# A change to a kernel

A Trainium2 kernel in raw Bass. Each change is traced through the code before it is run; then its result is given, and at the end why.

## The inputs

From the reference program:

~~~python
D_MODEL = 1024
BATCH = 1
SEQ = 256
DEPTH = 2
N_META = 16
D_RNN = D_MODEL
LRU_HEADS = 16
LRU_HEAD_DIM = D_RNN // LRU_HEADS
CONV_A = 4
LRU_C = 8.0
D_CONV = D_MODEL
CONV_B = 3
N_GROUPS = 4
EXPERTS_PER_GROUP = 8
N_EXPERTS = N_GROUPS * EXPERTS_PER_GROUP
TOP_K = 2
D_EXPERT = D_MODEL // 2
BLK = 128
N_MIXERS = 2
N_A_LAYERS = (DEPTH + 1) // 2
N_B_LAYERS = DEPTH // 2
ALPHA = (2.0 * DEPTH) ** 0.25
BETA = (8.0 * DEPTH) ** -0.25
LN_EPS = 1e-5
SSM_GROUP = 16
N_GROUPS_2 = D_MODEL // SSM_GROUP
SSM_STATE = 64
DT_MIN = 1e-3
DT_MAX = 1e-1
N_HEADS = 8
QK_NOPE = 128
QK_ROPE = 64
V_HEAD = 128
Q_LORA = 384
KV_LORA = 256
ROPE_THETA = 10000.0
Q_BLOCK = 128
SM_SCALE = (QK_NOPE + QK_ROPE) ** -0.5
NEG_INF = -1e30
D_FF = 4 * D_MODEL
N_A_LAYERS_2 = DEPTH // 2
N_B_LAYERS_2 = DEPTH - N_A_LAYERS_2
DN_ALPHA = (2 * DEPTH) ** 0.25
DN_BETA = (8 * DEPTH) ** -0.25
RMS_EPS = 1e-6
_drawn_inputs = setup_inputs
def setup_inputs(seed=0):
    out = dict(first_inputs(seed))
    for name, value in second_inputs(seed + 1).items():
        if name != "x":
            out[name + "_2"] = value
    return out
def setup_inputs(seed=0):
    import zlib
    import numpy as np
    out = dict(_drawn_inputs(seed))
    spreads = {}
    factors = {'lru_conv_b': 3.752,
     'lru_b_a': 8.0,
     'lru_b_i': 8.0,
     'moe_b_group': 8.0,
     'moe_b_expert': 7.02,
     'ssm_lam_re_2': 64.0,
     'ssm_lam_im_2': 45.768,
     'ssm_log_dt_2': 46.848,
     'ssm_b_re_2': 63.936,
     'ssm_b_im_2': 64.0,
     'ssm_c_re_2': 64.0,
     'ssm_c_im_2': 64.0,
     'kv_norm_g_2': 8.0,
     'q_norm_g_2': 8.0}
    for name, (base, spread) in spreads.items():
        noise = np.random.default_rng([zlib.crc32(name.encode()), seed]).standard_normal(out[name].shape)
        drawn = base * np.exp(spread * noise) if base else spread * noise
        out[name] = __import__('jax').numpy.asarray(drawn.astype(out[name].dtype))
    for name, factor in factors.items():
        out[name] = (out[name] * factor).astype(out[name].dtype)
    return out
~~~

## The kernel

This version passes the check below. Parts that the changes do not touch are left out, as marked.

~~~python
from contextlib import ExitStack
import math
import numpy as np
import concourse.bass as bass
from concourse import mybir
F32 = mybir.dt.float32
I32 = mybir.dt.int32
U32 = mybir.dt.uint32
ALU = mybir.AluOpType
ACT = mybir.ActivationFunctionType
AX = mybir.AxisListType
P = 128
# ... lines 13 to 15 left out
SEQ = 256
# ... lines 17 to 33 left out
SC_BANKS = ((4, 5, 2), (3, 6, 7))
# ... lines 35 to 37 left out
HEADS, NOPE, ROPE, VH = 8, 128, 64, 128
QL, KVL = 384, 256
SM_SCALE = (NOPE + ROPE) ** -0.5
# ... lines 41 to 48 left out
def first_and_second_block(nc, a, out):
    rot_dram = nc.dram_tensor("s5_rotations", [4, P, SLOT], F32).ap()
    ctx = ExitStack()
    with ctx:
# ... lines 53 to 84 left out
        share("act_constants", [("lam_exp", 1), ("p_dt", 1), ("p_tanh", 1), ("p_sin", 4), ("s5_ncre", 1), ("a_tab", 3),
                                ("latent_rms", 2), ("ckvT", 1), ("cqT_a", 2), ("cqT", 1)])
        share("pe_constants", [("par_turned", 1), ("s5_coef_turned", 1), ("s5_bb_turned", 2), ("ckv_turned", 1),
                               ("cq_turned", 1), ("qr_turned", 2), ("kr_turned", 1)])
# ... lines 89 to 92 left out
        share("projected_2", [("lru_gated", 8), ("sc_v", 8), ("s5_bu", ST), ("scores", 2 * HEADS)])
        share("projected_3", [("sc_bg", 8), ("s5_summed", ST), ("weighed", HEADS)])
        sems = {}
        def S(name):
            name = shared.get(name, name)
            if name not in sems:
                sems[name] = nc.alloc_semaphore(name)
            return sems[name]
        def nth(name, count):
            return S(name), base.get(name, 0) + count
        ring = sb("ring", [P, NSLOT, SLOT])
        work = sb("work", [P, 16384])
# ... lines 105 to 109 left out
        ident = sb("ident", [P, P])
        ones = sb("ones", [P, P])
        before = sb("before", [P, P])
# ... lines 113 to 121 left out
        eps_t = sb("eps_t", [P, 3])
# ... lines 123 to 131 left out
        ps = ctx.enter_context(nc.psum_tensor("ps", [P, 8, 512], F32))
# ... lines 133 to 147 left out
        def cols(w, c0, n):
            return w[:, c0:c0 + n].rearrange("(k p) n -> p k n", p=P)
        def rows(w, r0, n):
            return w[r0:r0 + n, :].rearrange("(k p) n -> p k n", p=P)
        plan = []
        def add(name, source, over):
            plan.append((name, source, over))
        lw, lo = a["lru_w_in"][0], a["lru_w_out"][0]
        for i, (n, c0) in enumerate((("lru_x0", D), ("lru_x1", D + 512), ("lru_y0", 0), ("lru_y1", 512))):
            add(n, cols(lw, c0, 512), ("lru_proj", 4 * i + 4))
        def add_rows(prefix, w, pieces, stage, blocks):
            for j in range(pieces):
                over = (f"{stage}_mixed", blocks) if j == pieces - 1 else (f"{stage}_piece", j + 1)
                add(f"{prefix}{j}", rows(w, 512 * j, 512), over)
        add_rows("lru_out", lo, 2, "mix0", 3)
        add("experts0", None, None)
        sw, so = a["sc_w_in"][0], a["sc_w_out"][0]
        for hf in range(2):
            for n, c0 in (("cg", D), ("v", 2 * D), ("bg", 0)):
                add(f"sc_{n}{hf}", cols(sw, c0 + 512 * hf, 512), (f"sc_{n}", 4 * hf + 4))
        add_rows("sc_out", so, 2, "mix1", 2)
        add("experts1", None, None)
        for t in range(4):
            add(f"s5_rot{t}", rot_dram[t], ("s5_summed", 8 * t + 8))
        gw, go = a["ssm_w_glu_2"][0], a["ssm_w_out_2"][0]
        for hf in range(2):
            add(f"glu_v{hf}", cols(gw, 512 * hf, 512), ("glu_proj", 4 * hf + 4))
            add(f"glu_g{hf}", cols(gw, D + 512 * hf, 512), ("glu_proj", 4 * hf + 4))
        add_rows("s5_out", go, 2, "s5", 2)
        def add_mlp(layer):
            for j in range(8):
                add(f"ff1_{layer}_{j}", cols(a["w_ff1_2"][layer], 512 * j, 512), (f"ff_proj{layer}", 4 * j + 4))
            add_rows(f"ff2_{layer}_", a["w_ff2_2"][layer], 8, f"mlp{layer}", 2)
        add_mlp(0)
        add("kv_a", cols(a["kv_w_a_2"], 0, KVL + ROPE), ("latent", 3))
# ... lines 183 to 189 stand in the diff
        expert_at = {}
        turns = [0] * NSLOT
        holder = [None] * NSLOT
        free_when = {}
        for name, _, over in plan:
            if name.startswith("experts"):
                six = [(at + j) % NSLOT for j in range(6)]
                order = []
                for b in range(2):
                    s = six[3 * b:3 * b + 3]
                    if s[0] + 1 == s[1]:
                        order.append((("gate", s[0]), ("up", s[1]), ("down", s[2])))
                    else:
                        order.append((("down", s[0]), ("gate", s[1]), ("up", s[2])))
                expert_at[name] = (order, list(turns))
                free_when[name] = list(holder)
                turns = [t + NE // 2 for t in turns]
                for b in range(2):
                    for kind, s in order[b]:
                        holder[s] = (("down" if kind == "down" else "gate_up") + name[-1], NE - 1 + b)
            else:
                s = at % NSLOT
                place[name], turn[name] = s, turns[s]
                free_when[name], holder[s] = holder[s], over
                turns[s] += 1
                at += 1
        def slot_wait(eng, name):
            eng.wait_ge(loaded[place[name]], 16 * (turn[name] + 1))
        def slot_view(name, k, n):
            return ring[:, place[name], 0:k * n].rearrange("p (k n) -> p k n", k=k)
        def region(start, *shape):
# ... lines 221 to 269 left out
        qnT = region(0, HEADS, SEQ)
        knT = region(2048, HEADS, SEQ)
        val = region(4096, 2, HEADS * VH)
        qrT = region(6144, HEADS // 2, SEQ)
        krT = region(7168, SEQ)
        oT = region(7424, HEADS, SEQ)
        ckv = region(9472, 2, KVL + ROPE)
        cq = region(10112, 2, QL)
        ckvT = region(10880, KVL // P, SEQ)
        cqT = region(11392, QL // P, SEQ)
        cos_t = region(12160, 2, ROPE // 2)
        sin_t = region(12224, 2, ROPE // 2)
        ang = region(12288, 2, ROPE // 2)
        angk = region(12352, 2, ROPE // 2)
        qr_in = region(12416, HEADS, ROPE)
        qr_rot = region(12928, HEADS, ROPE)
        prob = [region(13568 + 256 * b, SEQ) for b in range(2)] + [region(12416 + 256 * b, SEQ) for b in range(2)]
        probT = [region(14080 + 256 * b, 2, P) for b in range(2)]
        sq_sum = region(14592, 64)
        rope_u = region(14656, 512)
        pos_i = sb("pos_i", [P, 2], I32)
        pos_f = sb("pos_f", [P, 2])
        inv_f = region(15168, ROPE // 2)
        g_kv = region(15200, KVL)
        g_q = region(15456, QL)
        qr_rot_b = [qr_rot, qr_in]
        kr2 = region(15840, 2, 2, ROPE)
# ... lines 297 to 310 left out
        def _(sp):
# ... lines 312 to 355 left out
            for b, (t0, n) in enumerate(BLOCKS):
# ... lines 357 to 365 left out
            for i, w in enumerate((a["lru_w_a"][0], a["lru_w_i"][0])):
# ... lines 367 to 392 left out
        def _(pool):
            step = [0]
            def link(ins):
                step[0] += 1
                ins.then_inc(S("pool_step"), 1)
                pool.wait_ge(*nth("pool_step", step[0]))
            link(nc.gpsimd.memset(ident[:, :], 0.0))
            nc.gpsimd.affine_select(out=ident[:, :], in_=ident[:, :], compare_op=ALU.not_equal, fill=1.0,
                                    base=0, pattern=[[-1, P]], channel_multiplier=1).then_inc(S("ident"), 1)
# ... lines 402 to 432 left out
            def load_s5():
                for i, src in enumerate((a["ssm_lam_re_2"][0], a["ssm_lam_im_2"][0])):
# ... lines 435 to 439 left out
                for i, src in enumerate((a["ssm_c_re_2"][0], a["ssm_c_im_2"][0])):
# ... lines 441 to 454 left out
            def s5_by_sine(s):
                b = s % 2
                name = f"s5_rot{s // 8}"
                if s % 8 == 0:
                    slot_wait(pool, name)
# ... lines 460 to 480 left out
            for dst, src, n in ((inv_f, a["inv_freq"], ROPE // 2), (g_kv, a["kv_norm_g_2"], KVL), (g_q, a["q_norm_g_2"][0], QL)):
                pool.dma_start(dst[0:1, :], src.rearrange("(o n) -> o n", o=1)).then_inc(S("attn_rows"), 16)
            pool.wait_ge(*nth("attn_rows", 48))
            for dst in (inv_f, g_kv, g_q):
# ... lines 485 to 487 left out
        def _(pe):
            def transposes(n, blocks, hold, only=None, bank=0):
                for i, b in enumerate(blocks):
# ... lines 491 to 494 left out
                    for h in range(2):
# ... lines 496 to 498 left out
                        for c in range(4):
                            mm = pe.transpose(ps[:, bank + j % 2, c * P:c * P + m], hres[0:m, b, (4 * h + c) * P:(4 * h + c + 1) * P],
                                              ident[0:m, 0:m])
                        mm.then_inc(S(f"{n}_turned"), 1)
            def project(name, c, bank, t0, n, sem_):
                w = slot_view(name, DC, 512)
                for k in range(DC):
                    mm = pe.matmul(ps[:, bank, 0:n], w[:, k, P * c:P * c + P], hT[:, k, t0:t0 + n],
                                   start=(k == 0), stop=(k == DC - 1))
                mm.then_inc(S(sem_), 1)
            def project_part(name, c, bank, at, t0, n):
                w = slot_view(name, DC, 512)
                for k in range(DC):
                    mm = pe.matmul(ps[:, bank, at:at + n], w[:, k, P * c:P * c + P], hT[:, k, t0:t0 + n],
                                   start=(k == 0), stop=(k == DC - 1))
                return mm
            def rows_out(n, blocks, pieces, left, t_off):
                last = len(pieces) - 1
                def piece(p_, b):
                    m = BLOCKS[b][1]
                    t0 = BLOCKS[b][0] - t_off
                    w = slot_view(pieces[p_], 4, D)
# ... lines 521 to 526 left out
                for p_ in range(last - 1):
                    slot_wait(pe, pieces[p_])
# ... lines 529 to 531 left out
                for b in blocks:
                    slot_wait(pe, pieces[last - 1])
# ... lines 534 to 536 left out
                    slot_wait(pe, pieces[last])
                    piece(last, b).then_inc(S(f"{n}_mixed"), 1)
            def gate_up(x, bank, g):
                gu = ring[:, g:g + 2, :].rearrange("p u (k n) -> p k u n", k=DC)
                for k in range(DC):
                    for q in range(4):
                        mm = pe.matmul(ps[32 * q:32 * q + 32, bank, 0:256].rearrange("p (u n) -> p u n", u=2),
                                       x[:, k, :], gu[:, k, :, P * q:P * q + P], start=(k == 0), stop=(k == DC - 1))
                return mm
            def down(hT_, bank, s):
                w = ring[:, s, :].rearrange("p (k n) -> p k n", k=4)
                for k in range(4):
                    for q in range(4):
                        mm = pe.matmul(ps[32 * q:32 * q + 32, bank, 0:256], hT_[:, 32 * k:32 * k + 32],
                                       w[:, k, 256 * q:256 * q + 256], start=(k == 0), stop=(k == 3))
                return mm
            def dispatch(blocks, k0, n, bank, width):
                for k in range(k0, k0 + n):
                    for i, b in enumerate(blocks):
                        m = BLOCKS[b][1]
                        mm = pe.matmul(ps[:, bank, width * (k - k0):width * (k - k0) + width], hres[0:m, b, P * k:P * k + P],
                                       one_hot[0:m, i, 0:width], start=(i == 0), stop=(i == len(blocks) - 1), skip_group_check=True)
                return mm
            def combine(l, w, y, wm, first):
                for b in (1, 2):
                    t0 = BLOCKS[b][0] - (0 if l == 0 else NMETA)
                    for q in range(4):
                        r = slice(32 * q, 32 * q + 32)
                        mm = pe.matmul(ps[:, q, SEQ * (b - 1):SEQ * b], w[r, t0:t0 + P], y[r, :],
                                       start=(first and b == 1), stop=False, skip_group_check=True)
                if l == 0:
                    for h in range(2):
                        mm = pe.matmul(ps[:, 7, 64 * h:64 * h + 64], y[:, P * h:P * h + P], wm.rearrange("p q t -> p (q t)"),
                                       start=(first and h == 0), stop=False, skip_group_check=True)
                return mm
            def s5_constants(k):
                if k == 4:
                    pe.wait_ge(*nth("s5_coef", 1))
                    pe.wait_ge(*nth("meta_out", 1))
                    for i in range(4):
                        mm = pe.transpose(ps[:, 6, SG * i:SG * i + SG], pre[0:SG, 16 + 2 * i:18 + 2 * i, :], ident[0:SG, 0:SG])
                    mm.then_inc(S("s5_coef_turned"), 1)
                if k in (6, 7):
                    pe.wait_ge(*nth("s5_bb", k - 5))
                    pe.wait_ge(*nth("prep_out", k - 5))
                    for c in range(DC):
                        mm = pe.transpose(ps[:, 6, SS * c:SS * c + SS], (s5_t0, s5_t1)[k - 6][0:SS, P * c:P * c + P], ident[0:SS, 0:SS])
                    mm.then_inc(S("s5_bb_turned"), 1)
                if k >= 8:
                    pe.wait_ge(*nth("s5_cm", 4 * (k - 8) + 4))
                    pe.wait_ge(*nth("prep_out", k - 5))
                    for n in range(4):
                        mm = pe.transpose(ps[:, 6, P * n:P * n + P], s5_cm[n], ident[:, :])
                    mm.then_inc(S("s5_cm_turned"), 1)
            def moe(l):
                blocks = moe_blocks[l]
                nb = len(blocks)
                def logits(i):
# ... lines 595 to 597 left out
                    for k in range(DC):
                        pe.matmul(out_, hT[:, k, t0:t0 + m], w_route[:, l, k, :], start=(k == 0 and b == 1), stop=False,
                                  skip_group_check=True)
                    return pe.matmul(out_, ones[0:1, 0:m], b_route[0:1, l, :], start=False, stop=(i == nb - 1),
                                     skip_group_check=True)
# ... lines 603 to 616 left out
                for d_ in range(nb):
                    mm = pe.matmul(ps[:, 6, 32 * d_:32 * nb], (before if d_ == 0 else ones)[:, :], o[:, 0:32 * (nb - d_)],
                                   start=(d_ == 0), stop=(d_ == nb - 1), skip_group_check=True)
                mm.then_inc(S(f"ranks{l}"), 1)
                for j in range(nb):
                    mm = pe.matmul(ps[:, 7, P:P + 32], ones[:, :], o[:, 32 * j:32 * j + 32], start=(j == 0), stop=(j == nb - 1),
                                   skip_group_check=True)
# ... lines 624 to 629 left out
                for i, b in enumerate(blocks):
                    m = BLOCKS[b][1]
                    at = BLOCKS[b][0] - (0 if l == 0 else NMETA)
                    mm = pe.transpose(ps[0:4, 4, at:at + m], choices[0:m, i, :], ident[0:m, 0:m])
# ... lines 634 to 644 left out
                for e in range(NE):
# ... lines 646 to 662 left out
                    pe.transpose(ps[:, 4 + b, 256:256 + P], hid[b], ident[:, :]).then_inc(S(f"hid_turned{l}"), 1)
# ... lines 664 to 675 left out
                    if l == 0 and e == 0:
                        pe.wait_ge(*nth("meta_rows", 1))
                        for c in range(DC):
                            mm = pe.transpose(ps[:, 6, NMETA * c:NMETA * c + NMETA], meta_rows[:, P * c:P * c + P], ident[0:NMETA, 0:NMETA])
# ... lines 680 to 685 left out
                with pe.If(rounds > 1):
                    pe.wait_ge(*nth(f"y_ready{l}", NE))
                    with pe.Fori(1, rounds) as r:
                        with pe.Fori(0, NE) as e:
# ... lines 690 to 696 left out
                            pe.transpose(ps[:, 4, 256:256 + P], hid[0], ident[:, :]).then_inc(S(f"more_hid_turned{l}"), 1)
# ... lines 698 to 702 left out
            pe.wait_ge(*nth("ident", 1))
            transposes("x", [0, 1, 2], None)
            pe.wait_ge(*nth("vectors_loaded", 16 * 9))
            for c in range(DC):
                mm = pe.transpose(ps[:, 7, 14 * c:14 * c + 14], rowb[0:14, P * c:P * c + P], ident[0:14, 0:14])
# ... lines 708 to 719 left out
            for j in range(16):
# ... lines 721 to 723 left out
                if j % 4 == 0:
                    slot_wait(pe, name)
# ... lines 726 to 741 left out
            def sc_first(i):
                transposes("ffn0", [1, 2], "ffn0_normed", bank=6, only=i)
# ... lines 744 to 746 left out
                for c, kind in enumerate(("cg", "v", "bg")):
                    slot_wait(pe, f"sc_{kind}0")
# ... lines 749 to 758 left out
            for m in range(1, DC):
                for i, kind in enumerate(("cg", "v", "bg")):
                    name = f"sc_{kind}{m // 4}"
                    if m % 4 == 0:
                        slot_wait(pe, name)
                    if m >= 2:
                        pe.wait_ge(*nth("sc_z", m - 1))
                    bank = SC_BANKS[m % 2][i]
                    t0, n = (t_first, TC) if kind != "bg" else (NMETA, SEQ)
                    project(name, m % 4, bank, t0, n, f"sc_{kind}")
# ... lines 769 to 771 left out
            transposes("ffn1", [1, 2], "ffn1_normed", bank=6)
# ... lines 773 to 787 left out
            def s5_out(s0):
# ... lines 789 to 795 left out
                for term in range(4):
                    for s in (s0, s0 + 1):
# ... lines 798 to 801 left out
                        mm = pe.matmul(ps[c, 4 + m % 2, 0:SEQ], left, right, start=(term == 0), stop=(term == 3),
                                       skip_group_check=True)
# ... lines 804 to 811 left out
            for m in range(DC):
                for i, kind in enumerate("vg"):
                    name = f"glu_{kind}{m // 4}"
                    if m % 4 == 0:
                        slot_wait(pe, name)
                    if m >= 2:
                        pe.wait_ge(*nth("glu_done", m - 1))
                    w = slot_view(name, DC, 512)
# ... lines 820 to 825 left out
            def ff_first(layer, before_):
                name = f"ff1_{layer}_0"
                for i in range(2):
                    transposes(before_, [1, 2], f"{before_}_normed", only=i)
                    slot_wait(pe, name)
                    pe.wait_ge(*nth(f"{before_}_hT", 2 * i + 2))
                    for c in range(4):
                        mm = project_part(name, c, 2 + c, P * i, NMETA + P * i, P)
                        if i == 1:
                            mm.then_inc(S(f"ff_proj{layer}"), 1)
            def mlp(layer, before_):
                ff_first(layer, before_)
                for c in range(4, DFF // P):
                    name = f"ff1_{layer}_{c // 4}"
                    if c % 4 == 0:
                        slot_wait(pe, name)
                    if c >= 4:
                        pe.wait_ge(*nth(f"ff_relu{layer}", c - 3))
                    project(name, c % 4, 2 + c % 4, NMETA, SEQ, f"ff_proj{layer}")
                pe.wait_ge(*nth(f"ff_sq{layer}", DFF // P))
                rows_out(f"mlp{layer}", [1, 2], [f"ff2_{layer}_{j}" for j in range(8)], ff, NMETA)
            mlp(0, "s5")
            for b in range(2):
                transposes("mlp0", [1, 2], "mlp0_normed", only=b)
                pe.wait_ge(*nth("mlp0_hT", 2 * b + 2))
                for name, n, bank in (("kv_a", KVL + ROPE, 2), ("q_a", QL, 4)):
                    slot_wait(pe, name)
                    w = slot_view(name, DC, n)
                    for k in range(DC):
                        mm = pe.matmul(ps[:, bank + b, 0:n], hT[:, k, NMETA + P * b:NMETA + P * b + P], w[:, k, :],
                                       start=(k == 0), stop=(k == DC - 1))
                    mm.then_inc(S("latent"), 1)
            pe.wait_ge(*nth("kv_normed", 2))
            for k in range(KVL // P):
# ... lines 860 to 872 stand in the diff
            for h in range(HEADS):
                for k in range(2):
                    mm = pe.matmul(ps[:, 2 + h // 2, SEQ * (h % 2):SEQ * (h % 2) + SEQ], wkv[:, k, h, 0:NOPE], ckvT[:, k, :],
# ... lines 876 to 881 stand in the diff
                    bank = (7, 0, 1, 6)[2 * b + hh]
                    for k in range(2):
# ... lines 884 to 893 stand in the diff
                for k in range(3):
                    mm = pe.matmul(ps[:, 2 + h // 2, SEQ * (h % 2):SEQ * (h % 2) + SEQ], w[:, k, h % 4, 0:NOPE], cqT[:, k, :],
# ... lines 896 to 923 stand in the diff
                if u >= 4:
                    pe.wait_ge(*nth("score_max", u - 3))
                n = P * (b + 1)
                r = slice(64 * (h % 2), 64 * (h % 2) + 64)
                pe.matmul(ps[:, (2 + u % 4) % 4, 0:n], qnT[:, h, P * b:P * b + P], knT[:, h, 0:n], start=True, stop=False)
                pe.matmul(ps[:, (2 + u % 4) % 4, 0:n], qrT[r, h // 2, P * b:P * b + P], krT[r, 0:n], start=False, stop=True)\
                    .then_inc(S("scores"), 1)
            def turn(u):
                b = u % 2
                pe.wait_ge(*nth("prob_normed", u + 1))
                if u >= 2:
                    pe.wait_ge(*nth("probT", u - 1))
                for c in range(b + 1):
                    mm = pe.transpose(ps[:, 4 + b, P * c:P * c + P], prob[u % 4][:, P * c:P * c + P], ident[:, :])
                mm.then_inc(S("prob_turned"), 1)
            def weigh(u):
                h, b = u // 2, u % 2
                pe.wait_ge(*nth("probT", u + 1))
                if h >= 2 and b == 0:
                    pe.wait_ge(*nth("oT", h - 1))
                for c in range(b + 1):
                    mm = pe.matmul(ps[:, 6 + h % 2, P * b:P * b + P], val[:, c, VH * h:VH * h + VH], probT[b][:, c, :],
                                   start=(c == 0), stop=(c == b), skip_group_check=True)
                if b == 1:
                    mm.then_inc(S("weighed"), 1)
            for u in range(2 * HEADS + 4):
                if u < 2 * HEADS:
                    scores(u)
                if 3 <= u < 2 * HEADS + 3:
                    turn(u - 3)
                if u >= 4:
                    weigh(u - 4)
            pe.wait_ge(*nth("oT", HEADS))
# ... lines 957 to 959 left out
        def _(act):
            A = nc.scalar.activation
            step = [0]
            def link(ins):
                step[0] += 1
                ins.then_inc(S("act_step"), 1)
                act.wait_ge(*nth("act_step", step[0]))
            def evac_turned(n, blocks, bank=0, only=None):
                for i, b in enumerate(blocks):
# ... lines 969 to 971 left out
                    for h in range(2):
                        j = 2 * i + h
                        act.wait_ge(*nth(f"{n}_turned", j + 1))
                        A(hT[:, 4 * h:4 * h + 4, t0:t0 + m], ps[:, bank + j % 2, :].rearrange("p (c n) -> p c n", c=4)[:, :, 0:m],
                          ACT.Copy).then_inc(S(f"{n}_hT"), 1)
            def deviations(n, only=None):
                for i, b in enumerate(ln_blocks[n]):
# ... lines 979 to 982 left out
                    A(mean_var[0:m, i, 2:3], mean_var[0:m, i, 1:2], ACT.Sqrt, bias=eps_t[0:m, 0:1]).then_inc(S(f"{n}_sd"), 1)
            def s5_constants(k):
                if k == 2:
# ... lines 986 to 990 left out
                    A(pre[0:SG, 8, :], pre[0:SG, 7, :], ACT.Sin, scale=0.5).then_inc(S("p_sin"), 1)
# ... lines 992 to 994 left out
                    A(pre[0:SG, 10, :], pre[0:SG, 10, :], ACT.Sin, scale=-1.0, bias=eps_t[0:SG, 1:2]).then_inc(S("p_sin"), 1)
            def moe(l):
# ... lines 997 to 1006 left out
                for h in range(2):
                    act.wait_ge(*nth(f"dispatched{l}", h + 1))
                    A(xT[0][:, 4 * h:4 * h + 4, :], ps[:, 6 - h, :].rearrange("p (k s) -> p k s", k=4), ACT.Copy)\
                        .then_inc(S(f"xT_ready{l}"), 1)
                act.wait_ge(*nth(f"choices_turned{l}", 1))
                A(flat[:, 0:nt], ps[0:4, 4, 0:nt], ACT.Copy).then_inc(S(f"choices_flat{l}"), 1)
                act.wait_ge(*nth(f"choices_spread{l}", 1))
                A(spread[:, :, 0:nt], ps[:, 0:4, 0:nt], ACT.Copy).then_inc(S(f"spread_out{l}"), 1)
                for e in range(NE):
# ... lines 1016 to 1019 left out
                    A(hidT[b], ps[:, 4 + b, 256:256 + P], ACT.Copy).then_inc(S(f"hidT_ready{l}"), 1)
                    if j >= 2 and g + 1 < NGRP:
                        h = j - 2
                        act.wait_ge(*nth(f"dispatched{l}", 2 * g + 3 + h))
                        A(xT[(g + 1) % 2][:, 4 * h:4 * h + 4, :], ps[:, 6, :].rearrange("p (k s) -> p k s", k=4), ACT.Copy)\
                            .then_inc(S(f"xT_ready{l}"), 1)
                    if l == 0 and e == 0:
                        act.wait_ge(*nth("meta_turned", 1))
                        A(meta_h[:, :, :], ps[:, 6, 0:DC * NMETA].rearrange("p (c t) -> p c t", c=DC), ACT.Copy).then_inc(S("meta_out"), 1)
# ... lines 1029 to 1031 left out
                with act.If(rounds > 1):
                    with act.Fori(1, rounds) as r:
                        with act.Fori(0, NE) as e:
                            n = (r - 1) * NE + e
                            act.wait_ge(*nth(f"more_dispatched{l}", n + 1))
                            A(xT[0][:, :, 0:CAP], ps[:, 6, 0:DC * CAP].rearrange("p (k s) -> p k s", k=DC), ACT.Copy)\
# ... lines 1038 to 1041 left out
                            A(hidT[0], ps[:, 4, 256:256 + P], ACT.Copy).then_inc(S(f"more_hidT{l}"), 1)
                act.end_ifs()
                deviations(f"ffn{l}", only=0)
                if l == 0:
                    act.wait_ge(*nth("meta_squared", 1))
                    A(meta_acc[:, 2, :], ps[:, 5, 0:NMETA], ACT.Sqrt, scale=1.0 / D, bias=eps_t[:, 0:1]).then_inc(S("meta_sd"), 1)
                evac_turned(f"ffn{l}", blocks[-2:], bank=6, only=0)
                deviations(f"ffn{l}", only=1)
                evac_turned(f"ffn{l}", blocks[-2:], bank=6, only=1)
            evac_turned("x", [0, 1, 2])
            act.wait_ge(*nth("lam", 1))
            A(soft[:, 1, :], soft[:, 0, :], ACT.Exp, scale=-1.0).then_inc(S("lam_exp"), 1)
            def lru_gate_act(m):
                act.wait_ge(*nth("lru_gated", m + 1))
                A(lru_r[:, m, :], ps[:, m % 2, 0:T], ACT.Sigmoid, bias=par[:, m, 5:6]).then_inc(S("act_r"), 1)
                A(lru_i[:, m, :], ps[:, 6 + m % 2, 0:T], ACT.Sigmoid, bias=par[:, m, 6:7]).then_inc(S("lru_sig"), 1)
                act.wait_ge(*nth("act_r", m + 1))
                A(lru_r[:, m, :], lru_r[:, m, :], ACT.Tanh, scale=soft[:, 4, m:m + 1]).then_inc(S("lru_tanh"), 1)
            for j in range(DC):
                act.wait_ge(*nth("lru_proj", j + 1))
                A(lru_x[:, j, PAD_A:PAD_A + T], ps[:, 2 + j % 4, 0:T], ACT.Copy).then_inc(S("lru_evac"), 1)
# ... lines 1063 to 1066 left out
            for j in range(DC, 2 * DC):
                act.wait_ge(*nth("lru_proj", j + 1))
                A(lru_y[:, j - DC, :], ps[:, 2 + j % 4, 0:T], ACT.Copy).then_inc(S("lru_evac"), 1)
                if j < DC + 2:
                    lru_gate_act(j - 2)
                if j == DC + 2:
                    act.wait_ge(*nth("lru_tanh", DC))
                    A(lru_q[:, :, :], lru_r[:, :, :], ACT.Sqrt).then_inc(S("lru_sqrt"), 1)
# ... lines 1075 to 1079 left out
            def rotations(g):
# ... lines 1081 to 1084 left out
                A(rot[b][:, :, 0, :], rot[b][:, :, 0, :], ACT.Sin, scale=-2 * PI_IN, bias=eps_t[:, 1:2]).then_inc(S("rot_ready"), 1)
                A(rot[b][:, :, 1, :], rot[b][:, :, 1, :], ACT.Sin, scale=2 * PI_IN).then_inc(S("rot_ready"), 1)
            for m in range(DC):
# ... lines 1088 to 1090 left out
                A(sc_cg[m % 2], ps[:, SC_BANKS[m % 2][0], 0:TC], ACT.Copy).then_inc(S("sc_cg_out"), 1)
                if m >= 1:
                    rotations(m - 1)
            rotations(DC - 1)
            moe(1)
            act.wait_ge(*nth("maps_ready", 1))
            act.wait_ge(*nth("ffn1_normed", 2))
            A(s5_ncre, maps[:, 2], ACT.Copy, scale=-1.0).then_inc(S("s5_ncre"), 1)
            for m in range(DC):
                act.wait_ge(*nth("s5_y", m + 1))
                A(s5_g[:, m, :], s5_y[:, m, :], ACT.Gelu_apprx_tanh).then_inc(S("s5_g"), 1)
            for m in range(DC):
                act.wait_ge(*nth("glu_proj", m + 1))
                if m >= 2:
                    act.wait_ge(*nth("glu_done", m - 1))
                A(s5_sig[m % 2], ps[:, 2 * (m % 2) + 1, 0:SEQ], ACT.Sigmoid).then_inc(S("glu_sig"), 1)
            def mlp(layer, before_):
                for i in range(2):
                    deviations(before_, only=i)
                    evac_turned(before_, [1, 2], only=i)
                for c in range(DFF // P):
                    act.wait_ge(*nth(f"ff_proj{layer}", c + 1))
                    A(ff[:, c, :], ps[:, 2 + c % 4, 0:SEQ], ACT.Relu).then_inc(S(f"ff_relu{layer}"), 1)
            mlp(0, "s5")
            for i in range(2):
                deviations("mlp0", only=i)
                evac_turned("mlp0", [1, 2], only=i)
            act.wait_ge(*nth("angles", 1))
            A(sin_t, ang, ACT.Sin).then_inc(S("a_tab"), 1)
            A(angk, ang, ACT.Abs).then_inc(S("a_tab"), 1)
            act.wait_ge(*nth("a_tab", 2))
            A(cos_t, angk, ACT.Sin, scale=-1.0, bias=eps_t[:, 1:2]).then_inc(S("a_tab"), 1)
            for b in range(2):
                for i, (bank, n, full, dst) in enumerate(((2, KVL, KVL + ROPE, ckv), (4, QL, QL, cq))):
                    act.wait_ge(*nth("latent", 2 * b + i + 1))
                    A(dst[:, b, :], ps[:, bank + b, 0:full], ACT.Copy).then_inc(S("latent_out"), 1)
# ... lines 1127 to 1154 stand in the diff
                if u < 2 * HEADS:
                    n = P * (u % 2 + 1)
                    act.wait_ge(*nth("score_max", u + 1))
                    A(prob[u % 4][:, 0:n], prob[u % 4][:, 0:n], ACT.Exp, bias=sq_sum[:, 16 + u:17 + u], scale=1.0,
                      accum_out=sq_sum[:, 32 + u:33 + u]).then_inc(S("prob_exp"), 1)
                if u >= 3:
                    v = u - 3
                    act.wait_ge(*nth("prob_turned", v + 1))
                    A(probT[v % 2][:, 0:v % 2 + 1, :], ps[:, 4 + v % 2, 0:P * (v % 2 + 1)].rearrange("p (c n) -> p c n", n=P),
                      ACT.Copy).then_inc(S("probT"), 1)
            mlp(1, "mla")
            deviations("mlp1")
        @block.vector
        def _(dve):
            V = nc.vector
            step = [0]
            def link(ins):
                step[0] += 1
                ins.then_inc(S("dve_step"), 1)
                dve.wait_ge(*nth("dve_step", step[0]))
            def statistics(n, i, b):
                m = BLOCKS[b][1]
                x = tmps[i % 2][0:m, :]
                V.bn_stats(stats[0:m, i, 0:6], x[:, 0:512])
                link(V.bn_stats(stats[0:m, i, 6:12], x[:, 512:1024]))
                V.bn_aggr(mean_var[0:m, i, 0:2], stats[0:m, i, :]).then_inc(S(f"{n}_var"), 1)
            def normalised(n, i, b, write):
                m = BLOCKS[b][1]
                x = tmps[i % 2][0:m, :]
                if i == 0:
                    dve.wait_ge(*nth("rows_ready", 2 * (ln_order.index(n) + 1)))
# ... lines 1186 to 1189 left out
                link(V.reciprocal(mean_var[0:m, i, 3:4], mean_var[0:m, i, 2:3]))
                src, dst, bias = write(x, hres[0:m, b, :], bias_bc[0:m, :])
                V.scalar_tensor_tensor(out=dst, in0=src, scalar=mean_var[0:m, i, 3:4], in1=bias, op0=ALU.mult, op1=ALU.add)\
                    .then_inc(S(f"{n}_normed"), 1)
            def plain(x, dst, bias):
                return x, dst, bias
            def to_packed(x, dst, bias):
                return packed(x), two(dst, P), packed(bias)
            def mix_norm(n, write=plain):
                blocks = ln_blocks[n]
                for i, b in enumerate(blocks):
# ... lines 1201 to 1232 left out
            def route(l):
# ... lines 1234 to 1257 left out
                if l == 0:
                    for r in range(4):
                        V.tensor_copy(picks[:, r, :], ident[0:4, r:r + 1].to_broadcast([4, P]))
# ... lines 1261 to 1286 left out
                link(V.reciprocal(gsum, gsum))
                dve.wait_ge(*nth(f"vexp{l}", 1))
                link(V.tensor_scalar(p1, vexp, 1.0, None, ALU.add))
                link(V.reciprocal(p1, p1))
# ... lines 1291 to 1295 left out
                for k, (o, ix, rk) in enumerate(((o1, i1, rk1), (o2, i2, rk2))):
# ... lines 1297 to 1319 left out
            def prep_coef():
# ... lines 1321 to 1331 left out
                link(V.reciprocal(pr(11), pr(11)))
# ... lines 1333 to 1339 left out
            def prep_coef_2():
# ... lines 1341 to 1343 left out
                link(V.reciprocal(pr(11), pr(11)))
# ... lines 1345 to 1421 left out
            def moe(l):
# ... lines 1423 to 1487 left out
                for i, b in enumerate((1, 2)):
# ... lines 1489 to 1504 left out
                    if l == 0 and i == 0:
                        dve.wait_ge(*nth("meta_sd", 1))
                        link(V.reciprocal(meta_acc[:, 2, :], meta_acc[:, 2, :]))
# ... lines 1508 to 1518 left out
            V.memset(eps_t[:, 0:1], LN_EPS)
            V.memset(eps_t[:, 1:2], math.pi / 2)
            V.memset(eps_t[:, 2:3], RMS_EPS)
# ... lines 1522 to 1531 left out
            link(V.reciprocal(soft[:, 0, :], soft[:, 0, :]))
# ... lines 1533 to 1541 left out
            def lru_decay(m):
# ... lines 1543 to 1546 left out
                link(V.reciprocal(q, q))
# ... lines 1548 to 1607 left out
            def s5_rotate(s):
                b = s % 2
                name = f"s5_rot{s // 8}"
                if s % 8 == 0:
                    slot_wait(dve, name)
# ... lines 1613 to 1643 left out
                    s5_skip((s - 7) // 4)
            for m in range(DC):
                dve.wait_ge(*nth("glu_sig", m + 1))
                dve.wait_ge(*nth("s5_g", DC))
                V.tensor_tensor(s5_y[:, m, :], s5_sig[m % 2], ps[:, 2 * (m % 2), 0:SEQ], ALU.mult).then_inc(S("glu_done"), 1)
            mix_norm("s5")
            def mlp(layer):
                for c in range(DFF // P):
                    dve.wait_ge(*nth(f"ff_relu{layer}", c + 1))
                    V.tensor_tensor(ff[:, c, :], ff[:, c, :], ff[:, c, :], ALU.mult).then_inc(S(f"ff_sq{layer}"), 1)
                mix_norm(f"mlp{layer}")
            mlp(0)
            dve.wait_ge(*nth("pos_loaded", 32))
            dve.wait_ge(*nth("attn_bc", 3))
            link(V.tensor_copy(pos_f[:, :], pos_i[:, :]))
            for b in range(2):
                link(V.tensor_scalar(ang[:, b, :], inv_f, pos_f[:, b:b + 1], None, ALU.mult))
            link(V.tensor_scalar(angk, ang, 1.0 / TWO_PI, ROUNDER, ALU.mult, ALU.add))
            link(V.tensor_scalar(angk, angk, ROUNDER, None, ALU.subtract))
            for c in (PI2_A, PI2_B, PI2_C):
                link(V.scalar_tensor_tensor(out=ang, in0=angk, scalar=-c, in1=ang, op0=ALU.mult, op1=ALU.add))
            V.tensor_scalar(ang, ang, PI_IN, -PI_IN, ALU.min, ALU.max).then_inc(S("angles"), 1)
            def rotate(x, dst, nh, b):
                h = ROPE // 2
                c = cos_t[:, b:b + 1, :].to_broadcast([P, nh, h])
                s = sin_t[:, b:b + 1, :].to_broadcast([P, nh, h])
                u = [rope_u[:, 256 * i:256 * i + nh * h].rearrange("p (g n) -> p g n", g=nh) for i in range(2)]
                V.tensor_tensor(u[0], x[:, :, 0:h], c, ALU.mult)
                link(V.tensor_tensor(u[1], x[:, :, h:ROPE], s, ALU.mult))
                link(V.tensor_tensor(dst[:, :, 0:h], u[0], u[1], ALU.subtract))
# ... lines 1674 to 1690 stand in the diff
                V.tensor_copy(val[:, b, 512 * hh:512 * hh + 512], ps[:, (7, 0, 1, 6)[j], :]).then_inc(S("values_out"), 1)
            for b in range(2):
                dve.wait_ge(*nth("q_rope", b + 1))
                src = ps[:, (7, 0)[b], :].rearrange("p (h n) -> p h n", h=HEADS)
                rotate(src, qr_rot_b[b], HEADS, b).then_inc(S("q_rotated"), 1)
                dve.wait_ge(*nth("q_rotated", b + 1))
            dve.wait_ge(*nth("attn_left", 1))
            def mask_and_max(u):
                b = u % 2
                n = P * (b + 1)
                dve.wait_ge(*nth("scores", u + 1))
                if u >= 4:
                    dve.wait_ge(*nth("prob_turned", u - 3))
                x = prob[u % 4]
                sc = ps[:, (2 + u % 4) % 4, :]
                d_ = slice(P * b, P * b + P)
                if b == 1:
                    V.tensor_scalar(x[:, 0:P], sc[:, 0:P], SM_SCALE, None, ALU.mult)
                link(V.scalar_tensor_tensor(out=x[:, d_], in0=sc[:, d_], scalar=SM_SCALE, in1=causal, op0=ALU.mult, op1=ALU.add))
                V.tensor_reduce(sq_sum[:, 16 + u:17 + u], x[:, 0:n], AX.X, ALU.max, negate=True).then_inc(S("score_max"), 1)
            def normalise(u):
                b = u % 2
                n = P * (b + 1)
                dve.wait_ge(*nth("prob_exp", u + 1))
                link(V.reciprocal(sq_sum[:, 32 + u:33 + u], sq_sum[:, 32 + u:33 + u]))
                V.tensor_scalar(prob[u % 4][:, 0:n], prob[u % 4][:, 0:n], sq_sum[:, 32 + u:33 + u], None, ALU.mult).then_inc(S("prob_normed"), 1)
            causal = region(12416 + 512, P)
            link(V.tensor_scalar(causal, before[:, :], -BIG, None, ALU.mult))
            for u in range(2 * HEADS + 5):
                if u < 2 * HEADS:
                    mask_and_max(u)
                if 2 <= u < 2 * HEADS + 2:
# ... lines 1723 to 1747 left out
~~~

## The check

Each version is built for the chip and then run in the instruction-level simulator with its race detector on. The run must end, and the outputs must be finite and agree with the reference within bounds. A version can fail by a data race, a semaphore race, a deadlock, NaN or inf, wrong values, a read of memory that it has not written, or a refusal by the build. The simulator fills memory that was never written with NaN and refuses most reads of bytes that still belong to an earlier tile.

## Change 1, to the kernel above

~~~diff
--- before.py
+++ after.py
@@ -183,7 +183,7 @@
         add("q_a", cols(a["q_w_a_2"][0], 0, QL), ("latent", 4))
         add("kv_b", rows(a["kv_w_b_2"], 0, KVL), ("values", 4))
         for j in range(2):
-            add(f"q_b{j}", cols(a["q_w_b_2"][0], 768 * j, 768), ("q_rope", 2))
+            add(f"q_b{j}", cols(a["q_w_b_2"][0], 768 * j, 768), ("queries", 2 * j + 2))
         add_rows("attn_out", a["attn_w_o_2"][0], 2, "mla", 2)
         add_mlp(1)
         place, turn, at = {}, {}, 0
@@ -860,13 +860,6 @@
                 for b in range(2):
                     mm = pe.transpose(ps[:, 0, 256 * k + P * b:256 * k + P * b + P], ckv[:, b, P * k:P * k + P], ident[:, :])
             mm.then_inc(S("ckv_turned"), 1)
-            pe.wait_ge(*nth("q_normed", 2))
-            for k in range(2):
-                for b in range(2):
-                    mm = pe.transpose(ps[:, 1, 256 * k + P * b:256 * k + P * b + P], cq[:, b, P * k:P * k + P], ident[:, :])
-            for b in range(2):
-                mm = pe.transpose(ps[:, 6, P * b:P * b + P], cq[:, b, 2 * P:3 * P], ident[:, :])
-            mm.then_inc(S("cq_turned"), 1)
             pe.wait_ge(*nth("ckvT", 1))
             slot_wait(pe, "kv_b")
             wkv = slot_view("kv_b", 2, HEADS * (NOPE + VH)).rearrange("p k (h n) -> p k h n", h=HEADS)
@@ -876,6 +869,13 @@
                                    start=(k == 0), stop=(k == 1), skip_group_check=True)
                 if h % 2:
                     mm.then_inc(S("keys"), 1)
+            pe.wait_ge(*nth("q_normed", 2))
+            for k in range(2):
+                for b in range(2):
+                    mm = pe.transpose(ps[:, 1, 256 * k + P * b:256 * k + P * b + P], cq[:, b, P * k:P * k + P], ident[:, :])
+            for b in range(2):
+                mm = pe.transpose(ps[:, 6, P * b:P * b + P], cq[:, b, 2 * P:3 * P], ident[:, :])
+            mm.then_inc(S("cq_turned"), 1)
             pe.wait_ge(*nth("cqT", 1))
             for b in range(2):
                 for hh in range(2):
@@ -884,10 +884,34 @@
                         mm = pe.matmul(ps[:, bank, :].rearrange("p (h n) -> p h n", h=4), ckvT[:, k, P * b:P * b + P],
                                        wkv[:, k, 4 * hh:4 * hh + 4, NOPE:NOPE + VH], start=(k == 0), stop=(k == 1))
                     mm.then_inc(S("values"), 1)
+            for b in range(2):
+                bank = (7, 0)[b]
+                pe.wait_ge(*nth("values_out", b + 1))
+                for hh in range(2):
+                    slot_wait(pe, f"q_b{hh}")
+                    w = slot_view(f"q_b{hh}", 3, 768).rearrange("p k (h n) -> p k h n", h=4)
+                    for k in range(3):
+                        mm = pe.matmul(ps[:, bank, 256 * hh:256 * hh + 256].rearrange("p (h n) -> p h n", h=4),
+                                       cqT[:, k, P * b:P * b + P], w[:, k, :, NOPE:NOPE + ROPE],
+                                       start=(k == 0), stop=(k == 2), skip_group_check=True)
+                mm.then_inc(S("q_rope"), 1)
+            def rope_turned():
+                for b in range(2):
+                    pe.wait_ge(*nth("q_rotated", b + 1))
+                    pe.wait_ge(*nth("values_out", 4))
+                    for g in range(4):
+                        mm = pe.transpose(ps[:, (1, 6)[b], P * g:P * g + P], qr_rot_b[b].rearrange("p h n -> p (h n)")[:, P * g:P * g + P],
+                                          ident[:, :])
+                    mm.then_inc(S("qr_turned"), 1)
+                pe.wait_ge(*nth("k_rotated", 2))
+                pe.wait_ge(*nth("q_rotated", 1))
+                for b in range(2):
+                    mm = pe.transpose(ps[:, 7, P * b:P * b + P], kr2[:, b].rearrange("p a n -> p (a n)"), ident[:, :])
+                mm.then_inc(S("kr_turned"), 1)
             for h in range(HEADS):
                 name = f"q_b{h // 4}"
-                if h % 4 == 0:
-                    slot_wait(pe, name)
+                if h == HEADS - 2:
+                    rope_turned()
                 w = slot_view(name, 3, 768).rearrange("p k (h n) -> p k h n", h=4)
                 if h % 2 == 0:
                     pe.wait_ge(*nth("keys_out", h // 2 + 1))
@@ -896,28 +920,6 @@
                                    start=(k == 0), stop=(k == 2), skip_group_check=True)
                 if h % 2:
                     mm.then_inc(S("queries"), 1)
-            for b in range(2):
-                bank = (7, 0)[b]
-                pe.wait_ge(*nth("values_out", b + 1))
-                for hh in range(2):
-                    w = slot_view(f"q_b{hh}", 3, 768).rearrange("p k (h n) -> p k h n", h=4)
-                    for k in range(3):
-                        mm = pe.matmul(ps[:, bank, 256 * hh:256 * hh + 256].rearrange("p (h n) -> p h n", h=4),
-                                       cqT[:, k, P * b:P * b + P], w[:, k, :, NOPE:NOPE + ROPE],
-                                       start=(k == 0), stop=(k == 2), skip_group_check=True)
-                mm.then_inc(S("q_rope"), 1)
-            for b in range(2):
-                pe.wait_ge(*nth("q_rotated", b + 1))
-                pe.wait_ge(*nth("values_out", 4))
-                for g in range(4):
-                    mm = pe.transpose(ps[:, (1, 6)[b], P * g:P * g + P], qr_rot_b[b].rearrange("p h n -> p (h n)")[:, P * g:P * g + P],
-                                      ident[:, :])
-                mm.then_inc(S("qr_turned"), 1)
-            pe.wait_ge(*nth("k_rotated", 2))
-            pe.wait_ge(*nth("q_rotated", 1))
-            for b in range(2):
-                mm = pe.transpose(ps[:, 7, P * b:P * b + P], kr2[:, b].rearrange("p a n -> p (a n)"), ident[:, :])
-            mm.then_inc(S("kr_turned"), 1)
             pe.wait_ge(*nth("attn_left", 1))
             def scores(u):
                 h, b = u // 2, u % 2
@@ -1127,28 +1129,31 @@
                     A(rope_u[:, 0:n], ps[:, bank + b, 0:n], ACT.Square, accum_out=sq_sum[:, 2 * i + b:2 * i + b + 1])\
                         .then_inc(S("latent_sq"), 1)
                     act.wait_ge(*nth("latent_sq", 2 * b + i + 1))
-            for i, n in enumerate((KVL, QL)):
-                A(sq_sum[:, 4 + 2 * i:6 + 2 * i], sq_sum[:, 2 * i:2 * i + 2], ACT.Sqrt, scale=1.0 / n, bias=eps_t[:, 2:3])\
-                    .then_inc(S("latent_rms"), 1)
+                    if b == 1:
+                        A(sq_sum[:, 4 + 2 * i:6 + 2 * i], sq_sum[:, 2 * i:2 * i + 2], ACT.Sqrt, scale=1.0 / n, bias=eps_t[:, 2:3])\
+                            .then_inc(S("latent_rms"), 1)
             act.wait_ge(*nth("ckv_turned", 1))
             A(ckvT, ps[:, 0, :].rearrange("p (k n) -> p k n", k=2), ACT.Copy).then_inc(S("ckvT"), 1)
+            for j in range(4):
+                act.wait_ge(*nth("keys", j + 1))
+                A(knT[:, 2 * j:2 * j + 2, :], ps[:, 2 + j, :].rearrange("p (h n) -> p h n", h=2), ACT.Copy).then_inc(S("keys_out"), 1)
             act.wait_ge(*nth("cq_turned", 1))
             A(cqT[:, 0:2, :], ps[:, 1, :].rearrange("p (k n) -> p k n", k=2), ACT.Copy).then_inc(S("cqT_a"), 1)
             A(cqT[:, 2, :], ps[:, 6, 0:256], ACT.Copy).then_inc(S("cqT_a"), 1)
             act.wait_ge(*nth("cqT_a", 2))
             act.sem_inc(S("cqT"), 1)
+            def qr_evac():
+                for b in range(2):
+                    act.wait_ge(*nth("qr_turned", b + 1))
+                    A(qrT[:, :, P * b:P * b + P], ps[:, (1, 6)[b], :].rearrange("p (g n) -> p g n", g=4), ACT.Copy)\
+                        .then_inc(S("queries_out"), 1)
+                act.wait_ge(*nth("kr_turned", 1))
+                A(krT, ps[:, 7, 0:SEQ], ACT.Copy).then_inc(S("queries_out"), 1)
             for j in range(4):
-                act.wait_ge(*nth("keys", j + 1))
-                A(knT[:, 2 * j:2 * j + 2, :], ps[:, 2 + j, :].rearrange("p (h n) -> p h n", h=2), ACT.Copy).then_inc(S("keys_out"), 1)
-            for j in range(4):
+                if j == 3:
+                    qr_evac()
                 act.wait_ge(*nth("queries", j + 1))
                 A(qnT[:, 2 * j:2 * j + 2, :], ps[:, 2 + j, :].rearrange("p (h n) -> p h n", h=2), ACT.Copy).then_inc(S("queries_out"), 1)
-            for b in range(2):
-                act.wait_ge(*nth("qr_turned", b + 1))
-                A(qrT[:, :, P * b:P * b + P], ps[:, (1, 6)[b], :].rearrange("p (g n) -> p g n", g=4), ACT.Copy)\
-                    .then_inc(S("queries_out"), 1)
-            act.wait_ge(*nth("kr_turned", 1))
-            A(krT, ps[:, 7, 0:SEQ], ACT.Copy).then_inc(S("queries_out"), 1)
             act.wait_ge(*nth("queries_out", 7))
             act.sem_inc(S("attn_left"), 1)
             for u in range(2 * HEADS + 3):
@@ -1674,17 +1679,20 @@
                 V.tensor_tensor(u[0], x[:, :, 0:h], s, ALU.mult)
                 link(V.tensor_tensor(u[1], x[:, :, h:ROPE], c, ALU.mult))
                 return V.tensor_tensor(dst[:, :, h:ROPE], u[0], u[1], ALU.add)
-            dve.wait_ge(*nth("latent_rms", 2))
-            dve.wait_ge(*nth("latent_out", 4))
-            link(V.reciprocal(sq_sum[:, 8:12], sq_sum[:, 4:8]))
-            for i, (x, n, g, sem_) in enumerate(((ckv, KVL, g_kv, "kv_normed"), (cq, QL, g_q, "q_normed"))):
+            def latent_norm(i):
+                x, n, g, sem_ = ((ckv, KVL, g_kv, "kv_normed"), (cq, QL, g_q, "q_normed"))[i]
+                dve.wait_ge(*nth("latent_rms", i + 1))
+                dve.wait_ge(*nth("latent_out", 3 + i))
+                link(V.reciprocal(sq_sum[:, 8 + 2 * i:10 + 2 * i], sq_sum[:, 4 + 2 * i:6 + 2 * i]))
                 for b in range(2):
                     V.scalar_tensor_tensor(out=x[:, b, 0:n], in0=x[:, b, 0:n], scalar=sq_sum[:, 8 + 2 * i + b:9 + 2 * i + b],
                                            in1=g, op0=ALU.mult, op1=ALU.mult).then_inc(S(sem_), 1)
+            latent_norm(0)
             dve.wait_ge(*nth("a_tab", 3))
             for b in range(2):
                 link(rotate(ckv[:, b:b + 1, KVL:KVL + ROPE], kr2[:, b, 0:1, :], 1, b))
                 V.tensor_copy(kr2[:, b, 1, :], kr2[:, b, 0, :]).then_inc(S("k_rotated"), 1)
+            latent_norm(1)
             for j in range(4):
                 dve.wait_ge(*nth("values", j + 1))
                 b, hh = j // 2, j % 2
~~~

### Trace

Step 1. The diff, hunk by hunk.
- Plan: the ring slots of `q_b0` and `q_b1` are now released at `("queries", 2 * j + 2)`, that is 2 and 4, instead of `q_rope` 2.
- PE, first block: the `cq` transposes (banks 1 and 6, `cq_turned`) move from before the key matmuls (banks 2 to 5) to after them.
- PE, second block: the `q_rope` matmuls (banks 7 and 0) move ahead of the query matmuls. The `qr`/`kr` transposes (banks 1, 6, 7) become `rope_turned()`, called at h = 6.
- ACT: the two `latent_rms` Sqrts move inside the `b == 1` passes, `keys_out` moves ahead of `cqT`, and `qr_evac` runs before the fourth query evacuation.
- DVE: `latent_norm(0)`, then the key rotation, then `latent_norm(1)`. Waits on `latent_rms` and `latent_out` are split. `rope_u`, `sq_sum`, `ckv`, `cq` and `kr2` are touched.

Step 2. Slot release. Does any reader of `q_b0` come after `queries` 2? Its readers are the `q_rope` matmuls, now earlier in PE order, and heads 0 to 3. Head 1 gives `queries` 1, head 3 gives 2, head 5 gives 3 and head 7 gives 4. `q_b1` is read last at head 7. The Trainium skill's TensorE page says matmuls start and complete in program order, so both counts cover every read. The sequencer code that uses `over` is left out, but its format is unchanged.

Step 3. Key matmuls without the earlier `q_normed` wait. Banks 4 and 5 held the q latents, which ACT reads by Copy and Square. PE passes `pe.wait_ge(*nth("ckvT", 1))` before the keys. ACT issues the ckvT Copy after `act.wait_ge(*nth("latent_sq", 2 * b + i + 1))` has passed with value 4. Banks 2 to 5 are therefore free.

Step 4. The `cq` transposes follow with `q_normed` 2, writing banks 1 and 6. The values go to 7, 0, 1, 6: bank 0 is free after `ckvT`, and 1 and 6 after `cqT`, which ACT raises after waiting on `cqT_a` 2. ACT evacuates keys before waiting for `cq_turned`. PE needs no `keys_out` until the query loop, so no cycle forms there.

Step 5. Shared counters. `act_constants` is raised in the order a_tab 3, latent_rms 2, ckvT, cqT_a 2, cqT, all by ACT, matching the `share` order. `pe_constants` is raised as ckv_turned, cq_turned, qr_turned 2, kr_turned, again in list order. Waiting for `latent_rms` 1 means the fourth of these act_constants events counted from a_tab's first, which is the first Sqrt, and nothing else can supply it.

Step 6. `q_rope`: b = 0 writes bank 7 after `values_out` 1, b = 1 writes bank 0 after `values_out` 2. Both slot waits now stand before the rope matmuls. The loads of `q_b0` and `q_b1` depend on earlier holders, and the plan puts kv_a, q_a and kv_b between them and the MLP pieces. With at least six slots, as the six distinct expert slots imply, no holder is a later consumer.

Step 7. `rope_turned` at h = 6 waits for `q_rotated` 1 and 2 and `values_out` 4. DVE supplies these from `q_rope` and `values` without needing `queries`. Banks 1 and 6 were emptied by values_out 3 and 4, and bank 7 by q_rotated 1. ACT then takes queries 1, 2, 3, qr, kr and query 4. PE issues in the same order, and `queries_out` still totals 7. No deadlock appears.

Step 8. ACT's latent loop by hand:
- (b 0, i 0): Copy to ckv (`latent_out` 1), Square into `rope_u[:, 0:256]`, latent_sq 1.
- (b 0, i 1): Copy to cq (2), Square into `rope_u[:, 0:384]`, latent_sq 2.
- (b 1, i 0): Copy to ckv (3), Square, latent_sq 3, then Sqrt of `sq_sum[:, 0:2]` into columns 4:6, `latent_rms` 1.
- (b 1, i 1): wait `latent` 4, Copy to cq (4), Square into `rope_u[:, 0:384]`, latent_sq 4, Sqrt into columns 6:8, `latent_rms` 2.

The sources of each Sqrt are complete by the `latent_sq` wait. `n` is 256 and 384 in the two cases, as before.

Step 9. DVE `latent_norm(0)` waits for `latent_rms` 1 and `latent_out` 3. Both ckv copies are done at 3. It reads columns 4:6 and writes 8:10, while ACT may still write column 3 and columns 6:8. These are disjoint. The reciprocal is linked before its use as scalar.

Step 10. What does the key rotation touch? Inside `rotate`, `u = [rope_u[:, 256 * i:256 * i + nh * h] ...]`. With nh = 1 and h = 32 that is `rope_u` columns 0:32 and 256:288. `V.tensor_tensor(u[0], x[:, :, 0:h], c, ALU.mult)` writes the first range. Is ACT finished with `rope_u` by then? DVE has passed `latent_rms` 1, `latent_out` 3 and `a_tab` 3. Every one of these can be met before ACT issues the (b 1, i 1) Square, which writes columns 0:384 and so covers both ranges.

Step 11. Can another edge order the pair? The Square is covered by latent_sq 4, `latent_rms` 2 and later ACT increments, and of these DVE first waits for `latent_rms` 2, in `latent_norm(1)`, after both rotations. In the other direction ACT waits there for `latent` 4, raised by PE after `mlp0_hT` and the slot wait. ACT's next dependency on DVE's work is `ckv_turned`, after the Square. The old code waited `latent_rms` 2 and `latent_out` 4 ahead of `rotate`. The printed lines run directly from the Copy to the Square, so no hidden wait lies between. The write-write pair is unordered, and DVE's reads of u[0] and u[1] against the Square are unordered too; a late Square could put squares of q latents into kr2.

Step 12. The remaining DVE order: rotation reads ckv columns 256:320, which the norm leaves alone. `latent_norm(1)` waits for rms 2 and out 4, and its cq writes are guarded. The later q rotations use `rope_u` after `values` waits, well past the Squares.

Step 13. Weighing. Slots, banks, shared counters and the waiting chains hold. The scratch `rope_u` is shared by ACT's Square and DVE's rotation, and the split wait removed the only edge between them. The Trainium skill's overview says engines run in parallel and are ordered only by semaphores. The forecast is a data race on `rope_u`; corrupted rotated keys would be the secondary effect.

Verdict before the run: it fails with a data race (chance of passing: 5 in 100).

### Result

The version failed with a data race.

~~~text
RaceCondition: Single-core race (core 0)
WRITE(work) without proper synchronization with prior op WRITE(work) which is Activation instruction #358, but this WRITE is only synchronized with Activation instructions through #356.
Prior Instruction I-9018 : ACT Activation out=[dt.float32@work_set+14656:[[16384, 128], [1, 384]], dt.float32@work_set+14595:[[16384, 128], [1, 1]]] in=[dt.float32@ps_set+2560:[[4096, 128], [1, 384]], 0, 1, 0] func=ActivationFunctionType.Square  update:S[latent_sq]++1
Current Instruction I-11655 : DVE TensorTensor wait:S[act_constants]>=11 out=[dt.float32@work_set+14656:[[16384, 128], [1, 32]]] in=[dt.float32@work_set+9728:[[16384, 128], [1, 32]], dt.float32@work_set+12160:[[16384, 128], [1, 32]]] op=AluOpType.mult 
~~~

## Trying a fix

Steps 10 and 11 found it: Activation #358 squares 384 columns at 14656, and the DVE TensorTensor writing 32 there is covered only through #356. A repair needs disjoint scratch; columns 384:448 of `rope_u` avoid the Square and keep the early key rotation.

~~~diff
--- before.py
+++ after.py
@@ -1673,5 +1673,6 @@
                 c = cos_t[:, b:b + 1, :].to_broadcast([P, nh, h])
                 s = sin_t[:, b:b + 1, :].to_broadcast([P, nh, h])
-                u = [rope_u[:, 256 * i:256 * i + nh * h].rearrange("p (g n) -> p g n", g=nh) for i in range(2)]
+                u0, us = (384, h) if nh == 1 else (0, 256)
+                u = [rope_u[:, u0 + us * i:u0 + us * i + nh * h].rearrange("p (g n) -> p g n", g=nh) for i in range(2)]
                 V.tensor_tensor(u[0], x[:, :, 0:h], c, ALU.mult)
                 link(V.tensor_tensor(u[1], x[:, :, h:ROPE], s, ALU.mult))
~~~

The key rotation now uses columns 384:416 and 416:448, beyond the 384 squared columns and inside the 512 of `rope_u`. Query rotations keep their two halves and follow `latent_rms` 2. No count changes. The remaining risks are an earlier user of those bytes in left-out lines, and a left-out shared counter whose order of `queries` and `q_rope` the change reversed, which this first fault may have hidden. Chance of passing: 79 in 100.

The patched version passed the check.

The pass confirms that columns 384:448 of `rope_u` cure the fault and add no wait; the patched version was not run on a chip. "A repair needs disjoint scratch" is too strong: a wait for `latent_rms` 2 before the key rotation would also order the pair, giving up that overlap. The patch gives up nothing of the change. The forecast's risks about left-out lines were guesses, and no race or deadlock from them appeared.

## Why change 1 failed

The deciding rule is the Trainium skill's overview: engines run in parallel and only semaphores order them. Before the change both Sqrts followed every Square, so even the first `latent_rms` event lay behind the last write to the scratch. A chip would be exposed too: a late Square can overwrite the products `rotate` then reads, spoiling `kr2` (not run).

The trace in hindsight. The forecast was right, and by the reported cause. Steps 10 and 11 decided it, and both hold.

Step 6 rests on a left-out slot count, inferred as "at least six slots", and step 2 on unseen sequencer code. The patched version keeps the slot releases, bank reuse and wait chains of steps 2 to 9, so its pass supports those closures in the simulator. The trace named no second fault; corrupted rotated keys were its predicted consequence, which no run shows.

To carry over. When a combined wait is split so that a consumer starts earlier, check the scratch buffers as well as the data: list every read and write the old wait covered, including discarded elementwise outputs of an `accum_out` instruction, against everything the early consumer reads or writes, its temporaries included.
